# A change to a kernel

A Trainium2 kernel in raw Bass. Each change is traced through the code before it is run; then its result is given, and at the end why.

## The inputs

From the reference program:

~~~python
D_MODEL = 1024
BATCH = 1
SEQ = 512
DEPTH = 1
HEAD_DIM = 64
NA_HEADS = 8
NA_WIDTH = NA_HEADS * HEAD_DIM
NA_ROWS = 8
NA_COLS = 16
GRID_W = 64
DIL_PAIRS = ((128, 1), (512, 4), (2048, 16))
NB_GROUPS = len(DIL_PAIRS)
NB_HEADS_PER_GROUP = 4
NB_HEADS = NB_GROUPS * NB_HEADS_PER_GROUP
NB_WIDTH = NB_HEADS * HEAD_DIM
ALIBI_MAX_EXP = 8.0
LOCAL_QBLOCK = 64
D_FF = 2816
N_IN = 3 * NA_WIDTH + 3 * NB_WIDTH + 2 * D_MODEL
NORM_EPS = 1e-6
ATTN_SCALE = HEAD_DIM ** -0.5
DEPTH_2 = 2
PLE_DIM = 256
ROPE_THETA = 10000.0
EPS = 1e-6
NEG_INF = -1e30
A_HEADS = 8
A_KV_GROUPS = 2
A_CMP_LEN = 32
A_CMP_STRIDE = 16
A_CMP_HIDDEN = 256
A_SEL_LEN = 64
A_TOPK = 16
A_WINDOW = 512
A_Q_CHUNK = 128
A_FORCE_BONUS = 1e4
B_HEADS = 8
B_KV_HEADS = 2
B_WINDOW = 128
B_BLOCK = 128
C_HEADS = 8
C_Q_RANK = 256
C_KV_RANK = 256
C_NOPE = 64
C_ROPE = 32
C_V = 64
C_Q_BLOCK = 128
D_FF_2 = int(math.ceil(8 * D_MODEL / 3 / 256)) * 256
A_Q = A_HEADS * HEAD_DIM
A_KV = A_KV_GROUPS * HEAD_DIM
def setup_inputs(seed=0):
    out = dict(first_inputs(seed))
    for name, value in second_inputs(seed + 1).items():
        if name != "x":
            out[name + "_2"] = value
    return out
def setup_inputs(seed=0):
    import zlib
    import numpy as np
    out = dict(_drawn_inputs(seed))
    spreads = {}
    factors = {'ffn2_post_g': 3.46,
     'mix_norm_2': 4.234,
     'a_cmp_pos_k_2': 8.0,
     'b_sinks_2': 8.0,
     'c_q_norm_2': 8.0,
     'c_kv_norm_2': 8.0,
     'ple_norm_2': 7.033}
    for name, (base, spread) in spreads.items():
        noise = np.random.default_rng([zlib.crc32(name.encode()), seed]).standard_normal(out[name].shape)
        drawn = base * np.exp(spread * noise) if base else spread * noise
        out[name] = jnp.asarray(drawn.astype(out[name].dtype))
    for name, factor in factors.items():
        out[name] = (out[name] * factor).astype(out[name].dtype)
    return out
~~~

## The kernel

This version passes the check below. Parts that the changes do not touch are left out, as marked.

~~~python
from contextlib import ExitStack
import numpy as np
import concourse.bass as bass
from concourse import mybir
F32 = mybir.dt.float32
F32R = mybir.dt.float32r
I32 = mybir.dt.int32
ALU = mybir.AluOpType
ACT = mybir.ActivationFunctionType
AX = mybir.AxisListType.X
T = 512
DM = 1024
KC = 8
# ... lines 14 to 19 left out
K = 1024
# ... lines 21 to 39 left out
    def then_inc(self, *a):
        return self
    def wait_ge(self, *a):
        return self
    def matmul(self, *a, **k):
        return self
# ... lines 46 to 49 left out
    def copy(self, *a, **k):
        return self
    def tensor_copy(self, *a, **k):
        return self
    def tensor_tensor(self, *a, **k):
        return self
# ... lines 56 to 63 left out
    def reciprocal(self, *a, **k):
        return self
    def memset(self, *a, **k):
        return self
# ... lines 68 to 71 left out
        self.name, self.eng, self.sems, self.at, self.dry = name, eng, sems, at, dry
# ... lines 73 to 76 left out
    def wait_ge(self, *events):
        for ev in events:
            if ev is None or (self.dry and not isinstance(ev, list)):
                continue
            if isinstance(ev, list):
                self.wait_ge(*ev)
                continue
            for sem, v in self.at[ev]:
                if v > self.met.get(sem, 0):
                    self.met[sem] = v
                    self.eng.wait_ge(self.sems[sem], v)
    def then_inc(self, ins, sem, *events):
        self.count[sem] += 1
        for ev in events:
            self.at[ev] = [(sem, self.count[sem])]
        return ins.then_inc(self.sems[sem], 1)
    def here(self, ev):
        self.at[ev] = [(s, v) for s, v in self.count.items() if v]
class Ring:
    def __init__(self, bufs):
        self.bufs = bufs
        self.free = [[] for _ in bufs]
        self.n = 0
        self.out = set()
    def take(self):
        while self.n % len(self.bufs) in self.out:
            assert len(self.out) < len(self.bufs)
            self.n += 1
        i = self.n % len(self.bufs)
        self.n += 1
        self.out.add(i)
        return i, self.bufs[i], self.free[i]
    def give(self, i, *events):
        self.free[i] = list(events)
        self.out.remove(i)
class Plan:
    def __init__(self, nc, D, out):
        self.nc, self.D, self.out = nc, D, out
# ... lines 115 to 117 left out
        self.at = {}
        self.landed = {}
        self.names = 0
        self.turns = []
# ... lines 122 to 131 left out
    def step(self, kind, **k):
        k["kind"], k["n"] = kind, len(self.steps)
        self.steps.append(k)
        return k["n"]
    def now(self):
        n = self.step("here")
        return [(n, "pe"), (n, "act"), (n, "dve"), (n, "pool")]
# ... lines 139 to 143 left out
        self.at[ev] = [(sem, self.landed[sem])]
        return ev
    def load(self, dst, src, *t):
        self.nmisc += 1
        sem = f"m{self.nmisc % NMISC}"
        before = ("land", sem, self.landed[sem]) if sem in self.landed else None
        ev = self.landing(sem)
        self.step("load", dst=dst, src=src, t=[before, *t], sem=sem)
        return ev
    def tile(self, shape, off, dt=F32):
        self.names += 1
        return self.nc.alloc_sbuf_tensor_at(f"t{self.names}", shape, dt, offset=BASE + off)
    def cn(self, name):
        a, w = CONST[name]
        return self.con[:, a:a + w]
    def lay(self):
# ... lines 160 to 162 left out
        self.RA = RA = 92 * K
# ... lines 164 to 173 left out
        self.gh = t([128, 2, KC], o + 448)
        self.ones = t([128, 128], o + 512)
        self.acc = t([128, T], o + 1024)
        self.rstd = t([128, T], o + 3 * K)
        self.st = t([128, 256], o + 5 * K)
# ... lines 179 to 182 left out
        banks = [self.nc.alloc_psum_tensor(f"bk{i}", [128, T], F32) for i in range(8)]
        self.PB = Ring(banks[0:4])
        self.OB = Ring(banks[4:8])
        self.half = self.st[:, 240:248]
        self.vt = self.st[:, 232:240]
        self.nv = self.st[:, 248:256]
# ... lines 189 to 193 left out
        self.nv_tok = None
        self.oT_free = None
    def unit(self, name, m, c0, n, ahead=2):
# ... lines 197 to 200 left out
    def stream(self, ahead, on=("act", "dve")):
# ... lines 202 to 204 left out
        b, bank, bt = (ring or self.PB).take()
        ps = []
        for name, m, c0, chunks in parts:
# ... lines 208 to 212 left out
    def dense4(self, names, xs):
        got = [self.OB.take() for _ in names]
# ... lines 215 to 233 left out
    def split(self, hi, lo, src, *t):
        n = self.step("split", hi=hi, lo=lo, src=src, t=list(t))
        return [(n, "a"), (n, "d")]
# ... lines 237 to 244 left out
    def rms(self, width, tok, dst, free, n=4, squares=()):
        got = []
# ... lines 247 to 257 left out
        def second(nv=0, dst=dst, at=0):
# ... lines 259 to 272 left out
    def factor(self, n=4, behind=0):
        first, second, got = self.rms(DM, self.acc_tok, self.rstd[:], self.vec_now(), n=n)
# ... lines 275 to 294 left out
    def add_post(self, free):
        ft = []
# ... lines 297 to 302 left out
    def embed(self, l, m0, ps_at, w_at, free, raw_at=None):
        ps = self.tile([128, 2, 2, T], ps_at, F32R)
        ws = self.tile([128, 2, 2, 2, 256], w_at, F32R)
        raw, ready, sums = [], [], {}
# ... lines 307 to 310 left out
        def fetch():
# ... lines 312 to 314 left out
            for k in range(2):
                i, b, f = ring.take()
                b2 = b[:].rearrange("p (m k) -> p m k", m=2)
                src = self.D[f"plp{l}"][m0 + 2 * k:m0 + 2 * k + 2].rearrange("m p k -> p m k")
# ... lines 319 to 324 left out
        def product(j):
# ... lines 326 to 332 left out
        def store(j):
# ... lines 334 to 340 left out
    def postnorm(self, gain, ft, xt, gi, product, store, n=4):
        first, second, got = self.rms(DM, self.acc_tok, self.rstd[:], self.vec_now())
        self.stream(4, on=("act",))
        product(0)
        first()
        product(1)
        product(2)
        for j in range(3):
            store(j)
        second()
        self.stream(4, on=("dve",))
        pt = product(3)
        store(3)
        new, ht = [], []
        def normed(c):
            i, h, f = self.tmp.take()
            return i, h, self.step("normed", c=c, h=h, f=f, gain=gain(c), r=got[0], ft=ft[c])
        nxt = normed(0)
        for c in range(KC):
            i, h, s = nxt
            b = (self.step("added", c=c, h=h, t=[(s, "h"), xt[c]]), "d")
            self.tmp.give(i, b)
            if c < KC - 1:
                nxt = normed(c + 1)
            ht.append(self.gained(gi, c, b, pt))
            new.append(b)
        for c in range(KC):
            self.acc_tok, r = self.square_in(self.xT[:, c, :], c == 0, new[c], on="dve")
            new[c] = [new[c], r]
        self.factor(n, behind=1)
        return new, ht
    def ffn(self, name, ht, hook=None, wide=False):
        free = self.now()
# ... lines 374 to 393 left out
        for j in range(j0, FC):
            two = self.dense([(name + "_g", j, 0, list(range(8)))], self.hs(ht)) + self.dense(
# ... lines 396 to 515 left out
    def columns(self, base, h, step):
        st = self.st
# ... lines 518 to 522 left out
    def project(self, name, m, xs, dst, free, view=lambda a: a, M=128):
        return self.evacuate(self.PB, *self.dense([(name, m, 0, list(range(8)))], xs, M), dst, free, view=view, M=M)
    def evacuate(self, ring, b, bank, tok, dst, free, view=lambda a: a, M=128):
# ... lines 526 to 535 left out
    def tokens_first(self, name, ncol, per, xs, dst, free, toks_of=None, nk=8, by=None):
        if toks_of is None:
            toks_of = lambda a, t: a[:, t * 128:(t + 1) * 128]
        bs = [self.OB.take() for _ in range(4)]
        for k0 in range(0, nk, per):
            u, wh, wl = self.unit(name, 0, k0 * ncol, per * ncol)
            ws = []
            for j in range(per):
                xh, xl, xt = xs(k0 + j)
                ws.append(dict(k=k0 + j, wh=wh[:, j * ncol:(j + 1) * ncol], wl=wl[:, j * ncol:(j + 1) * ncol], xt=xt,
                               hh=[toks_of(xh, t) for t in range(4)], hl=[toks_of(xl, t) for t in range(4)]))
            n = self.step("tokens", u=u, ws=ws, outs=[b[1][:, 0:ncol] for b in bs], bts=[b[2] for b in bs], nk=nk,
                          by=by, dst=[dst(t) for t in range(4)], free=free, load_to=u + 4, split_to=u + 2)
            if k0 + per == nk:
                for t in range(4):
                    self.OB.give(bs[t][0], (n, "a", t))
            self.stage()
        return (n, "a", 3)
    def go(self):
        D, tile, RA = self.D, self.tile, self.RA
        tmp, PB, OB, st = self.tmp, self.PB, self.OB, self.st
        nm, sm, columns = self.nm, self.sm, self.columns
        cn = self.cn
        self.rope_done, self.rope_tok = [], []
        self.g_tok = self.landing("g")
        xt = [self.landing(f"x{c}") for c in range(KC)]
        self.landing("c")
        self.c_tok = self.landing("c")
        self.step("begin")
        self.one_tok, self.half_tok, self.gh_tok = ("one", "half", "gh")
        ht = []
        for c in range(KC):
            ht.append(self.gained(0, c, xt[c]))
            if c == 0:
                self.step("stream", load_to=-1, split_to=0, on=("act", "dve"))
            self.acc_tok, r = self.square_in(self.xT[:, c, :], c == 0, xt[c])
        self.factor()
        xs = self.ffn("f1", ht, hook=self.rope_tables())
        free = self.now()
# ... lines 575 to 581 stand in the diff
        qa = tile([128, 4, T], RA + 16 * K)
        ka = tile([128, 4, T], RA + 24 * K)
        va = tile([128, 4, T], RA + 32 * K)
        rp = tile([120, 127], RA + 72 * K)
        BT = [tile([128, 14, 64], RA + 40 * K + i * 3584) for i in range(8)]
        z = (self.step("zero", dst=rp[:], t=fr + self.rope_done), "d")
        z = self.load(rp[:, 48:79], D["rpb"], z)
# ... lines 589 to 595 left out
        v_t = self.tokens_first("va", 512, 2, H, lambda t: va[:, t, :], fr, by=(self.nv, self.nv_tok))
# ... lines 597 to 599 left out
        def na_table(h):
            w = []
            for a in range(2):
                src = bass.AP(D["rpbs"], (h * 15 + (1 - a)) * 8128 + 63, [[126, 64], [8128, 14], [1, 64]])
# ... lines 604 to 638 left out
        ga = self.gates("ga", range(8), H)
        gb = self.gates("gb", range(8), H)
        self.attend(self.batches(na_us), [None] + [[ga[i // 2]] if i % 2 == 0 else None for i in range(16)])
# ... lines 642 to 649 stand in the diff
        for g in range(3):
            o0 = RA + 16 * K + (g % 2) * 12 * K
            qg = tile([128, 2, T], o0)
            kg = tile([128, 2, T], o0 + 4 * K)
            vg = tile([128, 4, 256], o0 + 8 * K)
            frg = fr if g < 2 else self.now()
            qt_ = [self.project("qb", 2 * g + c, H, shaped(qg[:, c, :], g), frg, view=lambda a, g=g: perm_all(a, g))
# ... lines 657 to 665 stand in the diff
            if g > 0:
                order = [(t, hh) for t2 in (0, 2) for par in (0, 1) for t in (t2, t2 + 1) for hh in (par, par + 2)]
            def dil_cols(base, t, hh):
                return lambda n: st[:, base + 4 * t + hh:base + 4 * t + hh + 2 * (n - 1) + 1:2]
            for t, hh in order:
# ... lines 671 to 677 left out
                def opn(t=t, hh=hh, obk=obk):
                    if t not in obk:
                        obk[t] = OB.take()
                def done(tok, es, t=t, g=g, obk=obk, seen=seen):
                    seen.setdefault(t, []).append(es)
                    if len(seen[t]) < 4:
                        return
                    nw = seen[t]
# ... lines 686 to 692 stand in the diff
                    stm_t.append((n, "s"))
                us.append(dict(
                    half=hh % 2, most=4, w=(b - a) * 128,
# ... lines 696 to 698 left out
                    nm=nm(4 * t + hh), sm=sm(4 * t + hh), open=opn, done=done,
                    v=lambda a=a, b=b, hh=hh, vg=vg: [vg[:, j, hh * 64:(hh + 1) * 64] for j in range(a, b)],
                    vt=lambda v_t=v_t: v_t, o=lambda t=t, hh=hh, obk=obk: head_out(obk[t][1], hh),
# ... lines 702 to 736 stand in the diff
        self.down("wo", KC, xs, post, early=True, at=((1, fetch), (4, halves)))
        xt, ht = self.postnorm(lambda c: self.gn[:, 3, c:c + 1], ft, xt, 4, product, store)
        xs = self.ffn("f2", ht, wide=True)
        free = self.now()
        post, ft = self.add_post(free)
        fetch, halves, product, store = self.embed(1, 0, 40 * K, 32 * K, free)
        self.down("f2_d", FC, xs, post, early=True, at=((2, fetch), (4, halves)))
        xt, ht = self.postnorm(lambda c: self.gh[:, 1, c:c + 1], ft, xt, 6, product, store)
        for L in range(2):
            xt, ht = self.layer(L, xt, ht)
        first, second, got = self.rms(DM, self.acc_tok, self.rstd[:], self.vec_now())
# ... lines 748 to 754 left out
    def rope_tables(self):
        tile, RA, D = self.tile, self.RA, self.D
# ... lines 757 to 774 left out
                yield
        for i, d in enumerate(r):
            n = self.step("sine", i=i, r=d, t=done[i])
# ... lines 778 to 784 stand in the diff
        order = [(m0, n, m) for m0 in range(0, KC, group) for n in range(len(branches)) for m in range(m0, m0 + group)]
        got = []
        def fetch(j):
            if j < len(order):
                _, n, m = order[j]
                at, stored = self.gate_at[branches[n][0], branches[n][1] + m]
                i, g, f = back.take()
                got.append((i, g, self.load(g[:], self.D["gates"][at], f, stored)))
        for j in range(3):
            fetch(j)
# ... lines 795 to 803 stand in the diff
            if n == 0:
                ia, s, f = self.tmp.take()
                accs[m] = (ia, s)
                k = self.step("opened", g=g, t=ld, o=bb, to=to, s=s, f=f, sum=None)
                d = (k, "o")
            else:
                ia, s = accs[m]
                k = self.step("opened", g=g, t=ld, o=bb, to=to, s=g, f=None, sum=s)
                d = (k, "d")
            self.PB.give(bo, (k, "o"))
            back.give(i, d)
            if n == len(branches) - 1:
                k = self.step("merged", s=s, hi=mg[:, 0, m, :], lo=mg[:, 1, m, :], t=[d, fr])
                self.tmp.give(ia, (k, "a"), (k, "d"))
                toks[m] = [(k, "a"), (k, "d")]
        return lambda c: (mg[:, 0, c, :], mg[:, 1, c, :], toks[c])
    def rope(self, bank, b, tok, parts, cs, sn, tr, free, width, normed=False, then=None, later=False):
# ... lines 821 to 830 left out
        before = ("land", sem, self.landed[sem]) if sem in self.landed else None
# ... lines 832 to 835 left out
        self.step("swap", y=y, sw=sw, pairs=pairs, width=width // 2, t=[(n, "y"), fs, before], sem=sem)
# ... lines 837 to 849 left out
    def layer(self, L, xt, ht):
        D, tile, RA = self.D, self.tile, self.RA
        tmp, PB, OB, st = self.tmp, self.PB, self.OB, self.st
        nm, sm, columns, cn = self.nm, self.sm, self.columns, self.cn
        H = self.hs(ht)
        fr = self.now()
        s_ = str(L)
        oc = tile([128, 2, 4, T], RA, F32R)
        ob = tile([128, 2, 4, T], RA + 16 * K, F32R)
# ... lines 859 to 873 left out
        def latents():
# ... lines 875 to 879 left out
            first, second, got = self.rms(256, toks, rs2[:, 0, :], fr, squares=[squares[0:2], squares[2:4]])
# ... lines 881 to 897 left out
        def roped(name, m, dst, fr=fr, then=None):
# ... lines 899 to 919 left out
        def kpe():
            b, bank, tok = self.dense([("kpe" + s_, 0, 0, list(range(8)))], H)
            def put(r, d):
                k = self.step("kpe", dst=[kf[j].bufs[i][64 - 32 * j:96 - 32 * j, :] for j in range(2) for i in range(2)],
                              src=[r[64 - 32 * j:96 - 32 * j, :] for j in range(2) for i in range(2)], t=[d, fr])
                return [(k, "d")]
# ... lines 926 to 938 left out
        CX = lambda n: (lambda c: (cl[:, 0, 2 * n + c, :], cl[:, 1, 2 * n + c, :], clt[2 * n + c]))
# ... lines 940 to 942 left out
        def heads_in(m, later=False):
# ... lines 944 to 955 left out
            got = []
# ... lines 957 to 973 left out
        v_t = self.tokens_first("cv" + s_, 512, 2, CX(1), lambda t: cv[:, t, :], fr, nk=2)
# ... lines 975 to 1003 left out
        at = {1: 0, 5: 1, 8: 2, 12: 3, 13: 4}
        self.attend(self.batches(us), [[opened[at[i]]] if i in at else None for i in range(14)])
        fr = self.now()
# ... lines 1007 to 1012 left out
        v_t = v2_t
# ... lines 1014 to 1016 left out
        ob_t = []
# ... lines 1018 to 1046 left out
        at = {1: 6, 3: 7, 5: 8, 7: 9, 8: 10}
        self.attend(self.batches(us), [[opened[at[i]]] if i in at else None for i in range(9)])
        fr = self.now()
# ... lines 1050 to 1060 left out
        def keys(kv):
            K2 = k2[kv]
            flat = K2[:].rearrange("p a g t -> p a (g t)")
            def put(r, d):
                w_ = [self.split(flat[0:64, 0, 0:512], flat[0:64, 1, 0:512], r[0:64, :], d, fr, z),
                      self.split(flat[64:128, 0, 559:1071], flat[64:128, 1, 559:1071], r[64:128, :], d, fr, z)]
                kt2[kv].append(self.load(flat[64:128, :, 0:511], flat[0:64, :, 1:512], *w_[0], z))
                kt2[kv].append(self.load(flat[0:64, :, 560:1072], flat[64:128, :, 559:1071], *w_[1], z))
                kt2[kv].extend(w_)
                return w_[0] + w_[1]
# ... lines 1071 to 1129 left out
        b, bank, bt = PB.take()
# ... lines 1131 to 1206 left out
        at = {1: 15, 4: 16, 7: 17, 10: 18, 13: 19, 16: 20, 19: 21, 22: 22, 23: 23}
        self.attend(self.batches(us), [[opened[at[i]]] if i in at else None for i in range(24)])
        fr = self.now()
        mg = tile([128, 2, KC, T], RA + 48 * K, F32R)
# ... lines 1211 to 1215 left out
        def residual(gi, xt):
            new, ht = [], []
# ... lines 1218 to 1226 left out
        post, xt, ht = residual(7 + 3 * L, xt)
# ... lines 1228 to 1230 left out
        post, xt, ht = residual(8 + 3 * L, xt)
        self.down("f3" + s_ + "_d", FC, xs, post)
        self.factor()
        H = self.hs(ht)
        fr = self.now()
        if L == 0:
            fetch, halves, product, store = self.embed(1, 4, RA, RA + 8 * K, fr, raw_at=RA + 16 * K)
# ... lines 1238 to 1254 left out
        for m in range(KC):
            bring(m + 2)
            bg, gb, tg = self.dense([("plg" + s_, m, 0, list(range(8)))], H)
# ... lines 1258 to 1268 left out
        xt = new
        ht = []
        if L == 0:
            ht = [self.gained(9, c, xt[c], tg) for c in range(KC)]
            xt = [[a, b] for a, b in zip(xt, ht)]
# ... lines 1274 to 1282 left out
def perm_tile(a, g, t):
    if g == 0:
        return a[:, t * 128:(t + 1) * 128]
# ... lines 1286 to 1291 stand in the diff
        pe.matmul(o, wh, xh, start=start, stop=False)
        pe.matmul(o, wh, xl, start=False, stop=False)
        return pe.matmul(o, wl, xh, start=False, stop=stop)
    for s in P.steps:
        kind, n = s["kind"], s["n"]
        if kind == "here":
            e.here((n, "pe"))
        elif kind == "dense":
            e.wait_ge(s["bt"])
            for i, (u, tiles) in enumerate(s["parts"]):
                if u is not None:
                    e.wait_ge(("hi", u), ("lo", u))
                for j, (wh, wl, xh, xl, xt) in enumerate(tiles):
                    e.wait_ge(xt)
                    end = j == len(tiles) - 1
                    ins = three(s["bank"], wh, wl, xh, xl, i == 0 and j == 0, end and i == len(s["parts"]) - 1)
                    if end:
                        e.then_inc(ins, "sums", ("used", u), (n, "pe"))
        elif kind == "dense4":
            for c, k in s["order"]:
                u = s["us"][k][0]
                xh, xl, xt = s["xs"][c]
                e.wait_ge(("hi", u), ("lo", u), xt, s["bts"][k])
                wh, wl = (w[:, c * 128:(c + 1) * 128] for w in s["us"][k][1:])
                ins = three(s["banks"][k][:], wh, wl, xh, xl, c == 0, c == KC - 1)
                if c == KC - 1:
                    e.then_inc(ins, "sums", ("used", u), (n, "pe", k))
        elif kind == "tokens":
            u = s["u"]
            e.wait_ge(("hi", u), ("lo", u))
            for i, w in enumerate(s["ws"]):
                e.wait_ge(w["xt"])
                first, last = w["k"] == 0, w["k"] == s["nk"] - 1
                for t in range(4):
                    e.wait_ge(s["bts"][t])
# ... lines 1327 to 1330 left out
                    if t == 3 and i == len(s["ws"]) - 1:
                        e.then_inc(ins, "sums", ("used", u), (n, "pe", t))
                    elif last:
                        e.then_inc(ins, "sums", (n, "pe", t))
        elif kind == "var":
# ... lines 1336 to 1342 left out
            e.then_inc(ins, "stats", (n, "pe"))
        elif kind == "rstd":
            e.wait_ge(s["bt"], (n, "d"), P.one_tok)
            e.then_inc(pe.matmul(s["bank"][:], P.ones[:], s["dg"][:], start=True, stop=True), "stats", (n, "pe"))
# ... lines 1347 to 1358 left out
        elif kind == "turn":
            e.wait_ge(P.c_tok)
# ... lines 1361 to 1365 left out
        elif kind == "value":
            for b in s["bs"]:
                e.wait_ge(b["p"])
            for i in range(4):
                for j in range(4):
                    for k, b in enumerate(s["bs"]):
# ... lines 1372 to 1374 left out
                        e.wait_ge(v["vt"], v["ot"])
                        c = v["at"] + j * 128
                        end = j == len(v["v"]) - 1
                        ins = pe.matmul(v["o"], v["v"][j], b["PT"][:, c:c + 128], start=j == 0 and not v["add"], stop=end,
                                        skip_group_check=v["add"])
                        if end:
                            e.then_inc(ins, "values", (n, "pe", k, i))
        elif kind == "dil_out":
            e.wait_ge(s["bt"], s["now"], P.c_tok)
            for k, s0 in ((0, S_NM), (1, S_SM)):
# ... lines 1385 to 1394 stand in the diff
            for w in s["ws"]:
                ins = three(s["o"], w["xh"], w["xl"], w["wh"], w["wl"], w["start"], w["stop"])
            e.then_inc(ins, "sums", ("used", u), (n, "pe"))
        elif kind == "gelu":
            e.wait_ge(s["bt"], (n, "c"))
            for ch in range(2):
                ins = pe.transpose(s["bank"][:, ch * 70:ch * 70 + 69], s["x"][0:69, ch * 128:ch * 128 + 128],
                                   P.cn("ident")[0:69, 0:69])
            e.then_inc(ins, "stats", (n, "pe"))
        elif kind == "cmp_k":
# ... lines 1405 to 1408 left out
            e.then_inc(ins, "stats", (n, "pe"))
        elif kind == "cmp_v":
# ... lines 1411 to 1414 left out
            e.then_inc(ins, "stats", (n, "pe"))
# ... lines 1416 to 1433 left out
        elif kind == "cmp_value":
# ... lines 1435 to 1439 left out
            e.then_inc(ins, "values", (n, "pe"))
def scalar(e, P):
# ... lines 1442 to 1451 left out
    for s in P.steps:
        kind, n = s["kind"], s["n"]
        if kind == "here":
            e.here((n, "act"))
        elif kind in ("dense", "dense4", "squeeze"):
# ... lines 1457 to 1460 left out
        elif kind == "tokens":
            halves(s)
            if s["ws"][-1]["k"] == s["nk"] - 1:
                for t in range(4):
# ... lines 1465 to 1467 left out
                    else:
                        e.wait_ge(s["by"][1])
                        ins = act.activation(s["dst"][t], s["outs"][t], ACT.Copy, scale=s["by"][0][:, t:t + 1])
                    e.then_inc(ins, "acts", (n, "a", t))
        elif kind == "gain":
            e.wait_ge(s["t"], P.g_tok)
            gi, c = s["gi"], s["c"]
            e.then_inc(act.activation(P.hT[:, 0, c, :], P.xT[:, c, :], ACT.Copy, scale=P.gn[:, gi, c:c + 1]), "acts", (n, "a"))
        elif kind == "square":
            e.wait_ge(s["f"], s["t"])
            q = P.acc if s["q"] is None else s["q"]
            e.then_inc(act.activation(q[:], s["src"], ACT.Square), "acts", (n, "a"))
        elif kind == "rstd":
            e.wait_ge((n, "pe"), s["free"])
            e.then_inc(act.copy(s["dst"], s["bank"][:]), "acts", (n, "a"))
        elif kind == "keep":
            e.wait_ge(s["t"])
            e.then_inc(act.copy(s["dst"], s["bank"][:]), "acts", (n, "a"))
        elif kind == "swiglu":
            for w in s["ws"]:
                e.wait_ge((n, "g", w["j"]), w["fe"])
                e.then_inc(act.activation(w["e"][:], w["s"][:], ACT.Tanh, scale=0.5), "acts", (n, "t", w["j"]))
            for w in s["ws"]:
                e.wait_ge((n, "p", w["j"]), s["free"])
                e.then_inc(act.copy(w["hi"], w["s"][:]), "acts", (n, "a", w["j"]))
        elif kind == "split":
            e.wait_ge(s["t"])
            e.then_inc(act.copy(s["hi"], s["src"]), "acts", (n, "a"))
# ... lines 1496 to 1505 left out
        elif kind == "turn":
            for j, b in enumerate(s["bs"]):
                e.wait_ge((n, "pe", j), b["f"])
                e.then_inc(act.copy(b["PT"][:, 0:b["w"]], b["bank"][:, 0:b["w"]]), "acts", (n, "a", j))
        elif kind == "dil_out":
# ... lines 1511 to 1519 stand in the diff
                e.wait_ge((n, "d", g))
                e.then_inc(act.activation(a, a, ACT.Exp), "acts", (n, "a", g))
        elif kind == "sigmoid":
            e.wait_ge((n, "g"))
            e.then_inc(act.activation(s["s"][:], s["s"][:], ACT.Tanh, scale=0.5), "acts", (n, "t"))
        elif kind == "gated":
            e.wait_ge((n, "g"))
            e.then_inc(act.activation(s["s"][:], s["s"][:], ACT.Tanh, scale=0.5), "acts", (n, "t"))
        elif kind == "merged":
            e.wait_ge(s["t"])
            e.then_inc(act.activation(s["hi"], s["s"][:], ACT.Copy, scale=0.5), "acts", (n, "a"))
        elif kind == "sine":
            e.wait_ge(s["t"])
            e.then_inc(act.activation(s["r"][:], s["r"][:], ACT.Sin), "acts", (n, "a"))
        elif kind == "rope_in":
            if s["r"] is None:
                e.wait_ge(s["t"], s["f"])
                e.then_inc(act.copy(s["y"][:], s["bank"][:]), "acts", (n, "y"))
        elif kind == "copied":
            e.wait_ge(s["t"])
            e.then_inc(act.activation(s["dst"], s["src"], ACT.Square if s.get("square") else ACT.Copy), "acts", (n, "a"))
        elif kind == "gelu":
            e.wait_ge(s["t"], s["f"])
            e.then_inc(act.copy(s["x"][0:69, 0:256], s["src"]), "acts", (n, "c"))
            e.wait_ge((n, "y"))
            y = s["y"][:, 0:140].rearrange("p (c n) -> p c n", c=2)[:, :, 0:69]
            e.then_inc(act.activation(y, y, ACT.Tanh, scale=0.7978845608028654), "acts", (n, "t"))
        elif kind == "cmp_k":
            e.wait_ge((n, "pe"), s["free"])
            e.then_inc(act.copy(s["dst"][:], s["bank"][:, 0:64]), "acts", (n, "a"))
        elif kind == "cmp_v":
# ... lines 1551 to 1553 left out
            e.then_inc(ins, "acts", (n, "a"))
        elif kind == "gates":
            e.wait_ge(s["t"])
            e.then_inc(act.activation(s["sg"][:], s["src"], ACT.Tanh, scale=0.5), "acts", (n, "a"))
# ... lines 1558 to 1561 left out
def vector(e, P):
    dve = e.eng
    def rests(s):
        while e.parted <= min(s["split_to"], len(P.units) - 1):
# ... lines 1566 to 1569 left out
            e.then_inc(dve.tensor_tensor(lo, P.raw[u % NRAW][:, 0:n], hi.bitcast(F32), ALU.subtract), "rests", ("lo", u))
            e.parted += 1
    def vec(ins, *events):
        return e.then_inc(ins, "vecs", *events)
    for s in P.steps:
        kind, n = s["kind"], s["n"]
# ... lines 1576 to 1583 left out
        elif kind in ("dense", "dense4", "squeeze", "tokens"):
# ... lines 1585 to 1600 left out
            vec(dve.tensor_scalar(P.vt[:, 0:k], s["bank"][:, 0:k], 1.0 / s["width"], EPS, ALU.mult, ALU.add), (n, "d"))
# ... lines 1602 to 1608 left out
                vec(dve.tensor_copy(P.nv[:, 0:s["nv"]], P.vt[:, 0:s["nv"]]), (n, "nv"))
        elif kind == "by_rstd":
            e.wait_ge(s["r"], s["t"])
            vec(dve.tensor_tensor(s["dst"], s["src"], s.get("rs", P.rstd[0:s["dst"].shape[0], :]), ALU.mult), (n, "d"))
# ... lines 1613 to 1644 left out
                    e.then_inc(dve.tensor_tensor_reduce(b["S"][:, c:c + k], b["bank"][:, c:c + k], w["table"], -w["scale"],
                                                        w["init"], ALU.add, ALU.min, w["nm"]), "peaks", (n, "m", j, i))
# ... lines 1647 to 1655 left out
        elif kind == "norm":
# ... lines 1657 to 1669 left out
            else:
                for i in range(nh):
                    S = s["S"][:, at[i]:at[i + 1]]
                    if gate is None:
                        ins = dve.tensor_scalar(S, S, rs[:, i:i + 1], None, ALU.mult)
# ... lines 1675 to 1683 stand in the diff
                                         ALU.mult, ALU.add), (n, "d"))
# ... lines 1685 to 1713 stand in the diff
            vec(dve.tensor_tensor(x[:], s["g"][:], P.rstd[:], ALU.mult), (n, "g"))
            e.wait_ge((n, "t"), s["to"])
            vec(dve.scalar_tensor_tensor(x[:], x[:], 1.0, s["o"][:], ALU.add, ALU.mult), (n, "o"))
# ... lines 1717 to 1729 left out
        elif kind == "turns":
            w, y, ang = s["w"], s["y"], s["ang"]
            e.wait_ge(s["t"])
            if w == 0 and s["j"] == 0:
                vec(dve.tensor_copy(s["pf"][:], s["pi"][:]), (n, "f"))
                e.wait_ge((n, "f"), P.c_tok)
# ... lines 1736 to 1755 left out
            vec(dve.tensor_scalar(s["dst"][:], y[:], -3.1415925, None, ALU.max), (n, "d"))
        elif kind == "sine":
            i, r = s["i"], s["r"]
            if i % 2:
                e.wait_ge((n, "a"), P.c_tok)
                vec(dve.tensor_scalar(r[:], r[:], P.cn("sgn")[:, i // 2:i // 2 + 1], None, ALU.mult), (n, "d"))
        elif kind == "rope_in":
            src = s["bank"]
            if s["r"] is not None:
                src = s["y"]
# ... lines 1766 to 1769 left out
                ins = dve.tensor_tensor(dst[a:b], src[a:b, :], s["cs"][a:b], ALU.mult)
# ... lines 1771 to 1793 left out
                vec(dve.tensor_scalar(x[:, ch, :], s["bank"][:, ch * 70:ch * 70 + 69], s["hb"][:, ch:ch + 1], None, ALU.add),
                    (n, "b", ch))
# ... lines 1796 to 1823 left out
            vec(dve.scalar_tensor_tensor(S3, s["bank"][:, 0:256].rearrange("p (h n) -> p h n", h=8), 0.125, mk,
                                         ALU.mult, ALU.add), (n, "b"))
# ... lines 1826 to 1843 left out
            vec(dve.tensor_tensor(x, x, s["bank"][:], ALU.add), (n, "d"))
# ... lines 1845 to 1852 left out
def gpsimd(e, P):
    pool = e.eng
    for s in P.steps:
        kind, n = s["kind"], s["n"]
        if kind == "here":
            e.here((n, "pool"))
        elif kind == "load":
            e.wait_ge(s["t"])
            pool.dma_start(s["dst"], s["src"]).then_inc(e.sems[s["sem"]], 16)
        elif kind == "square":
            if s["q"] is not None and s["on"] == "pool":
                e.wait_ge((n, "a"), s["acc_t"])
                e.then_inc(pool.tensor_tensor(P.acc[:], P.acc[:], s["q"][:], ALU.add), "pools", (n, "p"))
# ... lines 1866 to 1875 left out
def sync(e, P):
    sp = e.eng
    def weights(to):
        while e.loaded <= min(to, len(P.units) - 1):
            i = e.loaded
            name, m, c0, n = P.units[i]
            if i >= NRAW:
                e.wait_ge(("hi", i - NRAW), ("lo", i - NRAW))
            sp.dma_start(P.raw[i % NRAW][:, 0:n], P.D[name][m, :, c0:c0 + n]).then_inc(e.sems[f"w{i % NRAW}"], 16)
            e.loaded += 1
    for s in P.steps:
        kind, n = s["kind"], s["n"]
        if kind == "begin":
            sp.dma_start(P.gn[:], P.D["gains"]).then_inc(e.sems["g"], 16)
            for c in range(KC):
                sp.dma_start(P.xT[:, c, :], P.D["xT"][:, c, :]).then_inc(e.sems[f"x{c}"], 16)
                if c in (0, 4):
                    weights(c // 4)
            sp.dma_start(P.con[:], P.D["const"]).then_inc(e.sems["c"], 16)
            sp.dma_start(P.gcn[:], P.D["cgains"]).then_inc(e.sems["c"], 16)
# ... lines 1896 to 1906 left out
            e.wait_ge([("land", sem, v) for sem, v in P.landed.items() if sem[0] in "omh"])
def build(nc, D, out):
    D = dict(D)
# ... lines 1910 to 1915 stand in the diff
        P.at["raw", u] = [(f"w{u % NRAW}", 16 * (u // NRAW + 1))]
    with ExitStack() as ctx:
        names = [n for group in SIGNALS.values() for n in group] + LANDINGS
# ... lines 1919 to 1941 left out
def _tf(w):
    k, n = w.shape
    return np.ascontiguousarray(w.reshape(k // 128, 128, n).transpose(1, 0, 2)).reshape(1, 128, -1)
# ... lines 1945 to 1949 left out
def _constants():
    c = np.zeros((128, NCONST), np.float32)
    def put(name, a):
        o_, w = CONST[name]
        c[0:a.shape[0], o_:o_ + a.shape[1]] = a
# ... lines 1955 to 1957 left out
    c0 = np.clip(p % 64 - 8, 0, 48)
    ok = (col[None, :] >= c0[:, None]) & (col[None, :] < c0[:, None] + 16)
    put("colmask", np.where(ok, 0.0, NEG).astype(np.float32))
    n = np.arange(32)
    end = np.where(n < 31, n * 16 + 31, 10 ** 6)
    tq = np.arange(4)[None, :, None] * 128 + p[:, None, None]
# ... lines 1964 to 1974 stand in the diff
    put("invf", np.stack([i64[p % 32], np.where((p >= 32) & (p < 96), i32[p % 16], f(0))], 1).astype(f))
    put("sgn", np.stack([np.where(p % 64 < 32, -1.0, 1.0), np.where(p % 32 < 16, -1.0, 1.0)], 1).astype(f))
    ca = np.zeros((128, 512), f)
    ca[:, 384:] = np.where(p[None, :] <= p[:, None], 0.0, NEG)
    put("causal", ca)
# ... lines 1980 to 1991 left out
def kernel(**inputs):
    import concourse.bacc as bacc
    from concourse.bass_utils import run_bass_kernel_spmd
    I = {k: np.asarray(v) for k, v in inputs.items()}
    A = {}
# ... lines 1997 to 2007 left out
    A["rpb"] = np.ascontiguousarray(I["na_rpb"][0].reshape(120, 31))
    A["sinks"] = np.ascontiguousarray(np.broadcast_to(I["b_sinks_2"][:, None, :], (2, 128, 8)))
    for n, p in (("f1", "ffn1"), ("f2", "ffn2")):
        A[n + "_g"], A[n + "_u"], A[n + "_d"] = (_fm(I[f"{p}_w_{k}"][0]) for k in ("gate", "up", "down"))
    w = I["w_in"][0]
    A["qka"] = _fm(w[:, 0:1024])
# ... lines 2014 to 2021 stand in the diff
    for l in range(2):
        s = str(l)
        w = I["w_in_2"][l]
        A["clat" + s] = _fm(w[:, 2072:2584])
        kpe, none = w[:, 2584:2616], np.zeros((DM, 32), np.float32)
        A["kpe" + s] = _tf(np.concatenate([none, kpe, kpe, none], 1))
# ... lines 2028 to 2060 left out
    D = {n: nc.dram_tensor("in_" + n, a.shape, mybir.dt.from_np(a.dtype), kind="ExternalInput").ap()
# ... lines 2062 to 2067 left out
~~~

## The check

Each version is built for the chip and then run in the instruction-level simulator with its race detector on. The run must end, and the outputs must be finite and agree with the reference within bounds. A version can fail by a data race, a semaphore race, a deadlock, NaN or inf, wrong values, a read of memory that it has not written, or a refusal by the build. The simulator fills memory that was never written with NaN and refuses most reads of bytes that still belong to an earlier tile.

## Change 1, to the kernel above

~~~diff
--- before.py
+++ after.py
@@ -575,7 +575,7 @@
         post, ft = self.add_post(free)
         fetch, halves, product, store = self.embed(0, 0, 40 * K, 32 * K, free)
         self.down("f1_d", FC, xs, post, early=True, at=((2, fetch), (4, halves)))
-        xt, ht = self.postnorm(lambda c: self.gh[:, 0, c:c + 1], ft, xt, 2, product, store, n=8)
+        xt, ht = self.postnorm(lambda c: self.gh[:, 0, c:c + 1], ft, xt, 2, product, store)
         H = self.hs(ht)
         fr = self.now()
         oa = tile([128, 2, 4, T], RA, F32R)
@@ -642,8 +642,12 @@
         fr = self.now()
         obf = tile([128, 6, T], RA + 40 * K)
         tb = tile([128, 4, 640], RA + 52 * K)
-        stm = tile([4, 6, T], RA + 62 * K)
+        stm = tile([128, 6, 128], RA + 62 * K)
         tb_t = self.load(tb[:], D["dil"], fr)
+        stm_z = (self.step("ones", dst=stm[:], t=fr), "d")
+        vn = tile([128, 4, 512], RA + 66 * K)
+        v_n = self.tokens_first("vb12", 512, 2, H, lambda t: vn[:, t, :], fr, by=(self.nv, self.nv_tok))
+        vst = self.load(D["values"].rearrange("(t p) c -> p t c", p=128), vn[:], v_n)
         stm_t, obf_t = [], []
         def shaped(a, g):
             return a if g == 0 else a.rearrange("p (r l) -> p r l", r=4)
@@ -657,9 +661,10 @@
                    for c in range(2)]
             kt_ = [self.project("kb", 2 * g + c, H, shaped(kg[:, c, :], g), frg, view=lambda a, g=g: perm_all(a, g))
                    for c in range(2)]
-            v_t = self.tokens_first(f"vb{g}", 256, 4, H, lambda t: vg[:, t, :], frg,
-                                    toks_of=lambda a, t, g=g: perm_tile(a, g, t),
-                                    by=(self.nv[:, 4 * (g > 0):4 * (g > 0) + 4], self.nv_tok))
+            if g == 0:
+                v_t = self.tokens_first("vb0", 256, 4, H, lambda t: vg[:, t, :], frg, by=(self.nv, self.nv_tok))
+            else:
+                v_t = self.load(vg[:], D["values"].rearrange("(l r) c -> l r c", r=4)[:, :, 256 * (g - 1):256 * g], frg, vst)
             us = []
             obk, seen = {}, {}
             order = [(t, hh) for t in range(4) for hh in (0, 2, 1, 3)]
@@ -686,7 +691,7 @@
                     b, bk, bt = PB.take()
                     n = self.step("dil_out", obank=obk[t][1], o=[perm_tile(obf[:, 2 * g + c, :], g, t) for c in range(2)],
                                   t=tok, free=fr, bank=bk, bt=bt, now=nw, t4=4 * t,
-                                  st=[perm_tile(stm[:, 2 * g + k_, :], g, t) for k_ in range(2)])
+                                  st=residues(stm, bk, g, t), st_t=stm_z)
                     OB.give(obk[t][0], (n, "o"))
                     PB.give(b, (n, "s"))
                     obf_t.append((n, "o"))
@@ -702,35 +707,31 @@
                     sms=dil_cols(S_SM, t, hh), rss=dil_cols(S_RS, t, hh), ot=lambda t=t, obk=obk: obk[t][2]))
             self.attend(self.batches(us), [[None] + [None] * 5 + [[gb[0]], [gb[1]]], [None, [gb[2]], [gb[3]], [gb[4]]],
                                            [None, [gb[5]], [gb[6]], [gb[7]]]][g])
-        fr0 = self.now()
-        wmin = tile([128, T], RA + 76 * K)[0:4, :]
+        wmin = tile([128, 128], RA + 65 * K)
         al = []
-        def shares():
-            n = self.step("shares", stm=stm, w=wmin, t=[stm_t, fr0])
-            def sums():
-                k = self.step("shares2", stm=stm, w=wmin, t=[(n, "a", g) for g in range(3)])
-                al.append((k, "d"))
-            self.turns.append(sums)
-        self.turns.append(shares)
+        n = self.step("shares", stm=stm, w=wmin, t=[stm_t, fr])
+        def sums(n=n):
+            k = self.step("shares2", stm=stm, w=wmin, t=[(n, "a", g) for g in range(3)])
+            al.append((k, "d"))
+        self.turns.append(sums)
         fr = self.now()
         ob = tile([128, 2, 6, T], RA + 16 * K, F32R)
         ob_t = []
-        def weigh():
-            two = Ring([tile([128, T], RA + (74 + 2 * n) * K) for n in range(2)])
-            two.free = [[fr], [fr, al]]
-            for c6 in range(6):
-                b, bank, bt = OB.take()
-                i, s, f = two.take()
-                n = self.step("weigh", c6=c6, stm=stm[:, 2 * (c6 // 2) + 1, :], al=al, bank=bank, bt=bt, s=s, f=f,
-                              o=obf[:, c6, :], ot=obf_t)
-                OB.give(b, (n, "d"))
-                wv = self.split(ob[:, 0, c6, :], ob[:, 1, c6, :], s[:], (n, "d"), fr)
-                two.give(i, *wv)
-                ob_t.append(wv)
+        weighed = [tile([128, 3, T], RA + (66 + 6 * i) * K) for i in range(2)]
+        def weigh(c0):
+            s = weighed[c0 // 3]
+            got = [OB.take() for r in range(4)]
+            n = self.step("weigh", cs=range(c0, c0 + 3), stm=stm, al=al, banks=[g[1] for g in got], bts=[g[2] for g in got],
+                          s=s, f=fr, o=obf[:, c0:c0 + 3, :], ot=obf_t)
+            for r in range(4):
+                OB.give(got[r][0], (n, "d", r))
+            for k in range(3):
+                ob_t.append(self.split(ob[:, 0, c0 + k, :], ob[:, 1, c0 + k, :], s[:, k, :], (n, "d", 3), fr))
         mg = tile([128, 2, KC, T], RA + 40 * K, F32R)
         xs = self.merge(mg, fr, [
             ("ga", 0, [("bra", 0, list(range(4)))], lambda c: (oa[:, 0, c, :], oa[:, 1, c, :], oa_t)),
-            ("gb", 0, [("brb", 0, list(range(6)))], lambda c: (ob[:, 0, c, :], ob[:, 1, c, :], ob_t[c]))], 4, before=weigh)
+            ("gb", 0, [("brb", 0, list(range(6)))], lambda c: (ob[:, 0, c, :], ob[:, 1, c, :], ob_t[c]))], 4,
+            hooks={(0, 0, 2): lambda: weigh(0), (0, 0, 3): lambda: weigh(3)})
         free = self.now()
         post, ft = self.add_post(free)
         fetch, halves, product, store = self.embed(0, 4, 40 * K, 32 * K, free)
@@ -778,7 +779,7 @@
             x = (n, "d") if i % 2 else (n, "a")
             self.rope_tok.append(self.load(D["rope"][i], d[:], x))
             self.rope_done.append(self.rope_tok[-1])
-    def merge(self, mg, fr, branches, group, before=None):
+    def merge(self, mg, fr, branches, group, hooks=None):
         toks = [None] * KC
         back = Ring([self.tile([128, T], self.RA + (80 + 2 * i) * K) for i in range(4)])
         back.free = [[fr] for _ in range(4)]
@@ -795,9 +796,10 @@
         accs = {}
         for j, (m0, n, m) in enumerate(order):
             fetch(j + 3)
-            if before is not None and (m0, n, m) == (0, 1, 0):
-                before()
-                fr = self.now()
+            if hooks:
+                hooks.get((m0, n, m), lambda: None)()
+                if (m0, n, m) == (0, 1, 0):
+                    fr = self.now()
             gname, g0, parts, xs_ = branches[n]
             bo, bb, to = self.dense([(nm_, m, c0, ch) for nm_, c0, ch in parts], xs_)
             i, g, ld = got[j]
@@ -1286,6 +1288,11 @@
     return a.rearrange("p (l r) -> p r l", r=4)[:, t, :]
 def perm_all(a, g):
     return a if g == 0 else a.rearrange("p (l r) -> p r l", r=4)
+def residues(stm, bank, g, t):
+    src = bank[0:4, 0:256].rearrange("p (k c) -> p k c", k=2)
+    if g > 0:
+        return [(stm[32 * t:32 * t + 4, 2 * g:2 * g + 2, :], src)]
+    return [(stm[32 * r:32 * r + 4, 0:2, 32 * t:32 * t + 32], src[:, :, r:r + 125:4]) for r in range(4)]
 def tensor(e, P):
     pe = e.eng
     def three(o, wh, wl, xh, xl, start, stop):
@@ -1385,10 +1392,15 @@
                 ins = pe.transpose(s["bank"][0:4, k * 128:(k + 1) * 128], P.st[:, s0 + s["t4"]:s0 + s["t4"] + 4], P.cn("ident"))
             e.then_inc(ins, "stats", (n, "pe"))
         elif kind == "weigh":
-            e.wait_ge(s["bt"], s["al"], P.c_tok)
-            c = s["c6"] % 2
-            e.then_inc(pe.matmul(s["bank"][:], P.cn("sel")[0:4, c * 128:(c + 1) * 128], s["stm"], start=True, stop=True),
-                       "stats", (n, "pe"))
+            e.wait_ge(*s["bts"], s["al"], P.c_tok)
+            for k, c6 in enumerate(s["cs"]):
+                c = c6 % 2
+                for r in range(4):
+                    ins = pe.matmul(s["banks"][r][:, k * 128:(k + 1) * 128],
+                                    P.cn("sel")[32 * r:32 * r + 4, c * 128:(c + 1) * 128],
+                                    s["stm"][32 * r:32 * r + 4, 2 * (c6 // 2) + 1, :], start=True, stop=True)
+                    if k == 2:
+                        e.then_inc(ins, "stats", (n, "pe", r))
         elif kind == "squeeze":
             u = s["u"]
             e.wait_ge(("hi", u), ("lo", u), s["t"], s["bt"])
@@ -1511,9 +1523,10 @@
             e.wait_ge(s["t"], s["free"])
             act.copy(s["o"][0], s["obank"][:, 0:128])
             e.then_inc(act.copy(s["o"][1], s["obank"][:, 128:256]), "acts", (n, "o"))
-            e.wait_ge((n, "pe"))
-            act.copy(s["st"][0], s["bank"][0:4, 0:128])
-            e.then_inc(act.copy(s["st"][1], s["bank"][0:4, 128:256]), "acts", (n, "s"))
+            e.wait_ge((n, "pe"), s["st_t"])
+            for dst, src in s["st"]:
+                ins = act.copy(dst, src)
+            e.then_inc(ins, "acts", (n, "s"))
         elif kind == "shares":
             for g in range(3):
                 a = s["stm"][:, 2 * g, :]
@@ -1675,9 +1688,9 @@
                     else:
                         ins = dve.tensor_scalar(S, S, rs[:, i:i + 1], gate[0][:, i:i + 1], ALU.mult, ALU.mult)
                 vec(ins, (n, "d"))
-        elif kind == "zero":
+        elif kind in ("zero", "ones"):
             e.wait_ge(s["t"])
-            vec(dve.memset(s["dst"], 0.0), (n, "d"))
+            vec(dve.memset(s["dst"], 1.0 if kind == "ones" else 0.0), (n, "d"))
         elif kind == "biased":
             e.wait_ge(s["t"], P.c_tok)
             vec(dve.scalar_tensor_tensor(s["bt"][:], s["bt"][:], 8.0, P.cn("colmask").unsqueeze(1).broadcast_to([128, 14, 64]),
@@ -1685,29 +1698,31 @@
         elif kind == "shares":
             stm, w = s["stm"], s["w"]
             e.wait_ge(s["t"])
-            vec(dve.tensor_tensor(w, stm[:, 0, :], stm[:, 2, :], ALU.min), (n, "w"))
+            vec(dve.tensor_tensor(w[:], stm[:, 0, :], stm[:, 2, :], ALU.min), (n, "w"))
             e.wait_ge((n, "w"))
-            vec(dve.tensor_tensor(w, w, stm[:, 4, :], ALU.min), (n, "v"))
+            vec(dve.tensor_tensor(w[:], w[:], stm[:, 4, :], ALU.min), (n, "v"))
             e.wait_ge((n, "v"))
             for g in range(3):
-                vec(dve.tensor_tensor(stm[:, 2 * g, :], w, stm[:, 2 * g, :], ALU.subtract), (n, "d", g))
+                vec(dve.tensor_tensor(stm[:, 2 * g, :], w[:], stm[:, 2 * g, :], ALU.subtract), (n, "d", g))
         elif kind == "shares2":
             stm, w = s["stm"], s["w"]
             e.wait_ge(s["t"])
             for g in range(3):
                 vec(dve.tensor_tensor(stm[:, 2 * g + 1, :], stm[:, 2 * g, :], stm[:, 2 * g + 1, :], ALU.mult), (n, "p"))
             e.wait_ge((n, "p"))
-            vec(dve.tensor_tensor(w, stm[:, 1, :], stm[:, 3, :], ALU.add), (n, "q"))
+            vec(dve.tensor_tensor(w[:], stm[:, 1, :], stm[:, 3, :], ALU.add), (n, "q"))
             e.wait_ge((n, "q"))
-            vec(dve.tensor_tensor(w, w, stm[:, 5, :], ALU.add), (n, "r"))
+            vec(dve.tensor_tensor(w[:], w[:], stm[:, 5, :], ALU.add), (n, "r"))
             e.wait_ge((n, "r"))
-            vec(dve.reciprocal(w, w), (n, "s"))
+            vec(dve.reciprocal(w[:], w[:]), (n, "s"))
             e.wait_ge((n, "s"))
             for g in range(3):
-                vec(dve.tensor_tensor(stm[:, 2 * g + 1, :], stm[:, 2 * g + 1, :], w, ALU.mult), (n, "d"))
+                vec(dve.tensor_tensor(stm[:, 2 * g + 1, :], stm[:, 2 * g + 1, :], w[:], ALU.mult), (n, "d"))
         elif kind == "weigh":
-            e.wait_ge((n, "pe"), s["f"], s["ot"])
-            vec(dve.tensor_tensor(s["s"][:], s["bank"][:], s["o"], ALU.mult), (n, "d"))
+            for r in range(4):
+                s4, o4 = (a.rearrange("p c (l r) -> p c l r", r=4)[:, :, :, r] for a in (s["s"][:], s["o"]))
+                e.wait_ge((n, "pe", r), s["f"], s["ot"])
+                vec(dve.tensor_tensor(s4, s["banks"][r][:, 0:384].rearrange("p (c l) -> p c l", c=3), o4, ALU.mult), (n, "d", r))
         elif kind == "gated":
             x = s["s"]
             e.wait_ge(s["tg"], s["r"], s["f"])
@@ -1910,6 +1925,7 @@
     D["rope"] = nc.dram_tensor("rope_scratch", [4, 128, T], F32).ap()
     D["gates"] = nc.dram_tensor("gate_scratch", [64, 128, T], F32).ap()
     D["embeds"] = nc.dram_tensor("embed_scratch", [16, 128, T], F32).ap()
+    D["values"] = nc.dram_tensor("value_scratch", [T, 512], F32).ap()
     D["rpbs"] = nc.dram_tensor("rpb_scratch", [120 * 8128], F32)
     P = Plan(nc, D, out)
     for u in range(len(P.units)):
@@ -1964,11 +1980,12 @@
     okc = (end[None, None, :] <= tq).reshape(128, 128)
     put("cmpneg", np.where(okc, 0.0, NEG).astype(np.float32))
     put("cmp01", okc.astype(np.float32))
-    sel = np.zeros((4, 2, 128), np.float32)
-    for ch in range(2):
-        for i in range(128):
-            sel[2 * ch + i // 64, ch, i] = 1.0
-    put("sel", sel.reshape(4, 256))
+    sel = np.zeros((128, 2, 128), np.float32)
+    for r in range(4):
+        for ch in range(2):
+            for i in range(128):
+                sel[32 * r + 2 * ch + i // 64, ch, i] = 1.0
+    put("sel", sel.reshape(128, 256))
     f = np.float32
     i64 = np.power(f(10000.0), -np.arange(0, 64, 2, dtype=f) / f(64)).astype(f)
     i32 = np.power(f(10000.0), -np.arange(0, 32, 2, dtype=f) / f(32)).astype(f)
@@ -2014,8 +2031,8 @@
     A["va"] = _tf(w[:, 1024:1536])
     A["qb"] = _fm(w[:, 1536:2304])
     A["kb"] = _fm(w[:, 2304:3072])
-    for g in range(3):
-        A[f"vb{g}"] = _tf(w[:, 3072 + 256 * g:3328 + 256 * g])
+    A["vb0"] = _tf(w[:, 3072:3328])
+    A["vb12"] = _tf(w[:, 3328:3840])
     A["ga"] = _fm(w[:, 3840:4864])
     A["gb"] = _fm(w[:, 4864:5888])
     A["bra"], A["brb"], A["wo"] = _fm(I["w_branch_a"][0]), _fm(I["w_branch_b"][0]), _fm(I["w_out"][0])
~~~

### Trace

**Step 1, the hunks in order.**
- `postnorm(...)` drops `n=8`: width of the token statistic and of `nv`.
- `stm` becomes `[128, 6, 128]` at RA+62K, filled by a new `ones` step. New `vn` `[128,4,512]` at RA+66K, unit `vb12`, store to DRAM `values`.
- For g=1,2 `v_t` is a DMA load of `vg` from `values`; g=0 uses `vb0`.
- `dil_out` gets `residues(...)` and `st_t`.
- `wmin` becomes `[128,128]` at RA+65K; `shares` is a direct step and `sums` the only turn. `weigh` takes 4 OB banks and 3 chunks; tiles at RA+66K and RA+72K.
- `merge` takes `hooks`; `residues` is added.
- PE `weigh`: 12 matmuls with K=4 from partitions 32r. ACT `dil_out`, DVE `ones`, `shares`, `shares2` and `weigh` are reworked.
- `D["values"]` is added, `sel` covers 128 partitions, and `vb1`/`vb2` merge into `vb12`.

**Step 2, bytes.** Per partition: `obf` 12 KiB at 40–52, `tb` 4·640·4 = 10 KiB at 52–62, `stm` 6·128·4 = 3 KiB at 62–65, `wmin` 512 B at 65–65.5, `vn` 8 KiB at 66–74. `weighed` takes 66–72 and 72–78. The old `stm` `[4,6,T]` took 12 KiB at 62–74, and the old `two` and `wmin` lay in 74–78. The outer extent is unchanged, and the `back` ring begins at 80.

**Step 3, `nv` narrowing.** Does anyone still need columns 4..7? The printed reader was `self.nv[:, 4*(g>0):...]`, now removed. `vb12` uses `scale=s["by"][0][:, t:t + 1]` with t=0..3 in natural token order, as `va` does. The lines inside `factor` that choose the `nv` count are left out; they cannot be checked here.

**Step 4, values through DRAM.** `vn[p,t,:]` is token 128t+p, and the store view `"(t p) c -> p t c"` puts it in row 128t+p. The g=1 load reads `"(l r) c -> l r c"`, columns 0:256, so `vg[l,r,:]` is token 4l+r. The removed `perm_tile(a,g,t)` gave token 4l+t in tile t: the same. g=2 takes columns 256:512, which are weight columns 3584:3840, the old `vb2`. Unit shape: `_tf` yields 8·512 columns; `per=2` takes 1024 at k0·512, ending at 4096.

Order: the store waits for `v_n` = `(n,"a",3)`, the last of four in-order ACT increments. Both loads pass `vst`, a full landing. The Trainium skill's "DMA: Bandwidth & Descriptors" says only a wait on the first DMA's completion orders a dependent DMA; the wait is there. Semaphore reuse is held by `before`. `value` waits on `v["vt"]`, now a landing.

**Step 5, reuse under `vg` and `vn`.** The g=2 load writes RA+24–28K, where the g=0 values were. It waits for `frg = self.now()`, which includes the PE count after g=0's `value` matmuls. The g=1 load writes 36–40K under `fr`, after the neighbourhood attention that read `va`. `weighed` overwrites `vn`: has the store finished reading? `f=fr` includes the PE count; those PE matmuls waited for the g=1 load, whose issue waited for `vst`. Closed transitively. `rp` at 72K was read by the store behind the bias tables, which that attention consumed before `fr`.

**Step 6, `residues`.** For g=0, t=1, r=3 the source is `src[:, :, 3:128:4]`, 32 columns, being tokens 128+3+4i. The destination is `stm[96:100, 0:2, 32:64]`, l=32+i, and token 4l+3 = 131+4i agrees. For r=0 the slice 0:125:4 has 32 elements too. For g=2, t=3: `stm[96:100, 4:6, :]` from `[4,2,128]`; tile 3 holds tokens 4l+3. Both sides are `[4,2,n]`. ACT moves partitions 0..3 to 32r..32r+3 at quadrant starts; the skill pages state no equality of source and destination partitions, though they do not describe this shift explicitly. The read starts at PSUM partition 0 in 4-byte elements.

**Step 7, unwritten rows.** `shares` now spans 128 partitions, while `dil_out` writes only 4 in each quadrant. `memset(..., 1.0)` waits on `fr`, and the first ACT copy waits on `s["st_t"]` = `stm_z`. Padding rows give w=1, difference 0, exp 1, product 1, sum 3, reciprocal 1/3: finite. The four used rows are covered by every t and g, 128 columns each. `shares` waits on all of `stm_t`.

**Step 8, `weigh` on PE.** For c0=3: k=0 has c6=3, c=1, `stm` index 3; k=1 has c6=4, c=0, index 5; k=2 has c6=5, c=1, index 5. `sel[32r+2ch+i//64, ch, i]` picks head 2ch+i//64 of residue r. Operands are `[4,128]` and `[4,128]`, both starting at 32r. Is r=3 legal? "TensorE: Matmul & The Clock Gate" lists 0/32/64/96 as row starts. Different row tiles of one tiling mode may not write one bank and quadrant at once; here residue r has its own `banks[r]`, so that hazard is absent. Each output is separate with `start=True`, so clearing bits destroys no sum. The increment for r comes at k=2, after that bank's two earlier matmuls, and MATMULs complete in program order.

**Step 9, `weigh` on DVE.** For r=2 it waits `(n,"pe",2)`, reads bank 2 columns 0:384 as `[128,3,128]`, and writes `s` tokens 4l+2. `obf` is in natural order through `perm_tile`, so the product matches. Only one input is in PSUM. PE may still be finishing bank 3, a different bank. `split` waits `(n,"d",3)`, the last of four in-order DVE increments.

**Step 10, rings.** Each `weigh` takes all four OB banks and returns them before ending. `merge` calls `dense` without a ring, so it uses PB. The attention's OB banks are returned at the fourth `done` per t. The second weigh's takes carry `(n,"d",r)` of the first.

**Step 11, hooks and `mg`.** Order: (0,0,0..3), then (0,1,0..3). `weigh(0)` runs at (0,0,2), `weigh(3)` at (0,0,3), filling six `ob_t` entries before (0,1,0) reads them. `mg` covers 40–72, over `obf`, `stm` and part of `weighed`. Its first write is `merged` at (0,1,0) with `t=[d, fr]`, and `fr = self.now()` was renewed there after both weighs and their splits. Closed.

**Step 12, the turn.** Does `shares2` stand before `weigh(0)`? If not, PE would wait for `al` ahead of the matmuls DVE needs. One turn must be popped within two `dense` calls; before, two turns within four. `tokens_first` shows one `self.stage()` per unit. The body of `stage` and any turns left by the gates are among the omitted lines, so this is likely but not provable. Removing `fr0` loses nothing: `wmin` at 65K lay under the bias tables, and the older `fr` covers them.

**Step 13, weighing.** Layout, values, lifetimes and bank use agree. Remaining doubts are the builder's acceptance of a K=4 matmul at partition 96 and the unseen turn timing. The riskiest new access is the `weighed` write over `vn`, closed by `frg, vst` on the g=1 load plus `f=fr`. The forecast is that the version will pass.

Verdict before the run: it passes the check (chance of passing: 82 in 100).

### Result

The version passed the check. It also gave the right result on a Trainium2 chip.

## Why change 1 passed

A near version failed with a data race:

~~~text
PsumBankConflict: PSUM bank conflict (core 0): PE WRITE(bk7) and the earlier PE WRITE(bk7) both use PSUM bank 7, partitions 0-31, and nothing orders them: the earlier instruction is PE instruction #3304 and engine PE is only synchronized with PE instructions through #3279. PSUM collision: two Tensor Engine matmuls from different row tiles (stationary operands at SBUF partitions 0 and 32, tiling mode 32x128) write the same PSUM bank quadrant (partitions 0-127 and 0-127) without ordering. The PE array runs different row tiles of one tiling mode concurrently; on trn2 this is NRT error 1004 (PSUM_COLLISION) at 4 or more fp32 columns per matmul and silently wrong sums at 1-2 columns.
[cut]
~~~

From that version to this one:

~~~diff
--- before.py
+++ after.py
@@ -718,16 +718,14 @@
         ob = tile([128, 2, 6, T], RA + 16 * K, F32R)
         ob_t = []
-        two = Ring([tile([128, T], RA + (74 + 2 * n) * K) for n in range(2)])
-        two.free = [[fr], [fr]]
+        weighed = [tile([128, 3, T], RA + (66 + 6 * i) * K) for i in range(2)]
         def weigh(c0):
-            for c6 in range(c0, c0 + 3):
-                b, bank, bt = OB.take()
-                i, s, f = two.take()
-                n = self.step("weigh", c6=c6, stm=stm[:, 2 * (c6 // 2) + 1, :], al=al, bank=bank, bt=bt, s=s, f=f,
-                              o=obf[:, c6, :], ot=obf_t)
-                OB.give(b, (n, "d"))
-                wv = self.split(ob[:, 0, c6, :], ob[:, 1, c6, :], s[:], (n, "d"), fr)
-                two.give(i, *wv)
-                ob_t.append(wv)
+            s = weighed[c0 // 3]
+            got = [OB.take() for r in range(4)]
+            n = self.step("weigh", cs=range(c0, c0 + 3), stm=stm, al=al, banks=[g[1] for g in got], bts=[g[2] for g in got],
+                          s=s, f=fr, o=obf[:, c0:c0 + 3, :], ot=obf_t)
+            for r in range(4):
+                OB.give(got[r][0], (n, "d", r))
+            for k in range(3):
+                ob_t.append(self.split(ob[:, 0, c0 + k, :], ob[:, 1, c0 + k, :], s[:, k, :], (n, "d", 3), fr))
         mg = tile([128, 2, KC, T], RA + 40 * K, F32R)
         xs = self.merge(mg, fr, [
@@ -1395,10 +1393,13 @@
             e.then_inc(ins, "stats", (n, "pe"))
         elif kind == "weigh":
-            e.wait_ge(s["bt"], s["al"], P.c_tok)
-            c = s["c6"] % 2
-            for r in range(4):
-                ins = pe.matmul(s["bank"][:, r * 128:(r + 1) * 128], P.cn("sel")[32 * r:32 * r + 4, c * 128:(c + 1) * 128],
-                                s["stm"][32 * r:32 * r + 4, :], start=True, stop=True)
-            e.then_inc(ins, "stats", (n, "pe"))
+            e.wait_ge(*s["bts"], s["al"], P.c_tok)
+            for k, c6 in enumerate(s["cs"]):
+                c = c6 % 2
+                for r in range(4):
+                    ins = pe.matmul(s["banks"][r][:, k * 128:(k + 1) * 128],
+                                    P.cn("sel")[32 * r:32 * r + 4, c * 128:(c + 1) * 128],
+                                    s["stm"][32 * r:32 * r + 4, 2 * (c6 // 2) + 1, :], start=True, stop=True)
+                    if k == 2:
+                        e.then_inc(ins, "stats", (n, "pe", r))
         elif kind == "squeeze":
             u = s["u"]
@@ -1719,7 +1720,8 @@
                 vec(dve.tensor_tensor(stm[:, 2 * g + 1, :], stm[:, 2 * g + 1, :], w[:], ALU.mult), (n, "d"))
         elif kind == "weigh":
-            e.wait_ge((n, "pe"), s["f"], s["ot"])
-            vec(dve.tensor_tensor(perm_all(s["s"][:], 1), s["bank"][:].rearrange("p (r l) -> p r l", r=4),
-                                  perm_all(s["o"], 1), ALU.mult), (n, "d"))
+            for r in range(4):
+                s4, o4 = (a.rearrange("p c (l r) -> p c l r", r=4)[:, :, :, r] for a in (s["s"][:], s["o"]))
+                e.wait_ge((n, "pe", r), s["f"], s["ot"])
+                vec(dve.tensor_tensor(s4, s["banks"][r][:, 0:384].rearrange("p (c l) -> p c l", c=3), o4, ALU.mult), (n, "d", r))
         elif kind == "gated":
             x = s["s"]
~~~

The easiest place to break was the row tiles of `weigh`. Each chunk is built by four matmuls with K=4, whose operands start at partitions 0, 32, 64 and 96. The near version sent all four to one bank, `s["bank"][:, r * 128:(r + 1) * 128]`, with no wait between them. Its message reports the rule: matmuls from different row tiles, "stationary operands at SBUF partitions 0 and 32", wrote bank 7 unordered. Those starts fit r=0 and r=1, though the message does not print the step, so the pair is likely. Disjoint columns gave no protection. The PSUM page also requires software to keep different row tiles out of one bank at the same time.

Here `got = [OB.take() for r in range(4)]` gives four banks, and `s["banks"][r][:, k * 128:(k + 1) * 128]` ties each residue's row tile to its own. The three matmuls sharing a bank, k=0 to 2, use the same row tile. The increment at k == 2 lets VectorE read bank r after its third matmul. `OB.give(got[r][0], (n, "d", r))` makes the second `weigh` wait for that read before the bank changes hands. The four residues are gathered by VectorE into tokens 4l+r.

The trace in hindsight. The forecast was right. Step 8 decided it: it names the row-tile rule and closes it with `banks[r]`; steps 9 and 10 close the read and the reuse of the banks. Step 13 ranked the `weighed` write over `vn` as riskiest, while the near run shows the bank choice of step 8 to be the sharper place. The pass settles three open doubts for this program: the K=4 matmul at partition 96 and the ACT copy from partitions 0..3 to 32r in step 6 were accepted and gave right values, and `shares2` ran in time for `weigh(0)`. Step 12 rested on the omitted body of `stage`, and step 3 on the omitted lines of `factor`.

To carry over. When one matmul is split into several with operands at different 32-partition starts, check that no two of those row tiles of one tiling mode write the same PSUM bank quadrant without a wait or an explicit drain, even at disjoint columns, and that each bank's reader waits for its last matmul.
